# A change to a kernel

A Trainium2 kernel in raw Bass. Each change is traced through the code before it is run; then its result is given, and at the end why.

## The inputs

From the reference program:

~~~python
D_MODEL = 1024
BATCH = 1
SEQ = 256
DEPTH = 2
N_MIXERS = 2
Q_BLOCK = 128
ROPE_THETA = 10000.0
NORM_EPS = 1e-6
DIFF_HEAD_DIM = 64
DIFF_HEADS = D_MODEL // (2 * DIFF_HEAD_DIM)
DIFF_QK_WIDTH = DIFF_HEADS * 2 * DIFF_HEAD_DIM
DIFF_V_DIM = 2 * DIFF_HEAD_DIM
DIFF_V_WIDTH = DIFF_HEADS * DIFF_V_DIM
MLA_NOPE = 128
MLA_ROPE = 64
MLA_QK_DIM = MLA_NOPE + MLA_ROPE
MLA_V = 128
MLA_HEADS = D_MODEL // MLA_V
MLA_Q_LORA = 3 * D_MODEL // 8
MLA_KV_LORA = D_MODEL // 4
MLA_A_WIDTH = MLA_Q_LORA + MLA_KV_LORA + MLA_ROPE
N_GROUPS = 8
EXPERTS_PER_GROUP = 8
N_EXPERTS = N_GROUPS * EXPERTS_PER_GROUP
TOP_K = 2
EXPERT_FF = D_MODEL // 4
DEPTH_2 = 1
HEAD_DIM = 64
N_HEADS_SWA = D_MODEL // (2 * HEAD_DIM)
N_KV_SWA = max(1, N_HEADS_SWA // 4)
N_HEADS_FOX = D_MODEL // (2 * HEAD_DIM)
WINDOW = 128
BLOCK = 128
D_FF = ((8 * D_MODEL // 3 + 127) // 128) * 128
CONV_WIDTH = 3
EPS = 1e-6
NEG = -1e30
Q_A = N_HEADS_SWA * HEAD_DIM
KV_A = N_KV_SWA * HEAD_DIM
F_B = N_HEADS_FOX
def setup_inputs(seed=0):
    out = dict(first_inputs(seed))
    for name, value in second_inputs(seed + 1).items():
        if name != "x":
            out[name + "_2"] = value
    return out
def setup_inputs(seed=0):
    import zlib
    import numpy as np
    out = dict(_drawn_inputs(seed))
    spreads = {}
    factors = {'diff_lambda_k2': 4.106,
     'mla_q_a_norm': 5.603,
     'mla_kv_a_norm': 2.992,
     'mla_q_norm': 7.694,
     'mla_k_norm': 5.313,
     'moe_b_group': 3.882,
     'moe_b_expert': 3.93,
     'b_ada_2': 3.371,
     'g_attn_2': 7.717,
     'b_f_2': 3.42,
     'sinks_2': 170.309,
     'g_mlp_2': 4.803,
     'conv_b_2': 8.0}
    for name, (base, spread) in spreads.items():
        noise = np.random.default_rng([zlib.crc32(name.encode()), seed]).standard_normal(out[name].shape)
        drawn = base * np.exp(spread * noise) if base else spread * noise
        out[name] = __import__('jax').numpy.asarray(drawn.astype(out[name].dtype))
    for name, factor in factors.items():
        out[name] = (out[name] * factor).astype(out[name].dtype)
    return out
~~~

## The kernel

This version passes the check below. Parts that the changes do not touch are left out, as marked.

~~~python
import math
from contextlib import ExitStack
import numpy as np
import concourse.bass as bass
from concourse import mybir
ALU = mybir.AluOpType
ACT = mybir.ActivationFunctionType
F32 = mybir.dt.float32
I32 = mybir.dt.int32
AX = mybir.AxisListType.X
P = 128
S = 256
TT = S // P
D = 1024
# ... lines 15 to 33 left out
MLA_Q, MLA_KV, MLA_QK, NOPE = 384, 256, 192, 128
# ... lines 35 to 38 left out
SPAN = 3 * P
# ... lines 40 to 70 left out
    before = (np.arange(P)[:, None] < np.arange(P)[None, :]).astype(np.float32)
# ... lines 72 to 76 left out
def build(nc, t, out):
    with ExitStack() as ctx:
# ... lines 79 to 88 left out
        def shared(kind, total):
            if kind not in counted_up:
                counted_up[kind] = [ctx.enter_context(nc.semaphore(kind)), 0]
            signal = Signal(*counted_up[kind])
            counted_up[kind][1] += total
            return signal
        X = sb("X", [P, TT, D])
        hn = sb("hn", [P, TT, D])
# ... lines 97 to 102 left out
        stat = sb("stat", [P, 512])
# ... lines 104 to 108 left out
        ident, ones, before = at["ident"], at["ones"], at["before"]
# ... lines 110 to 138 left out
        bank = [ctx.enter_context(nc.psum_tensor(f"bank{i}", [P, NB], F32)) for i in range(8)]
# ... lines 140 to 180 left out
        def norm_stage(tile_ready, gain, shift=None, extra=(), late_root=False):
            st = Stage()
            squares, rooted = shared("norm_squares", TT), shared("norm_rooted", TT)
            scaled = shared("norm_scaled", 0 if late_root else TT)
            turned, out_v, out_a = shared("norm_turned", TT), shared("norm_out_v", TT), shared("norm_out_a", TT)
            ssq, rstd = stat[:, 0:TT], stat[:, 2:2 + TT]
            def square(act, tt):
                tile_ready(act, tt)
                nc.scalar.activation(hn[:, tt, :], X[:, tt, :], ACT.Square,
# ... lines 190 to 196 left out
            def scale(dve, tt):
                tile_ready(dve, tt)
                dve.wait_ge(*rooted(tt + 1))
                nc.vector.tensor_scalar(hn[:, tt, :], X[:, tt, :], rstd[:, tt:tt + 1], None,
                                        ALU.mult).then_inc(scaled.sem, 1)
            def turn(pe, tt):
# ... lines 203 to 206 left out
                rows = X if late_root else hn
# ... lines 208 to 211 left out
            def evac(eng, tt, scalar):
# ... lines 213 to 215 left out
                for k in range(4):
                    c = k + 4 * scalar
                    dst, ps = hT[:, c, tt * P:(tt + 1) * P], bank[4 + 2 * tt + scalar][:, k * P:(k + 1) * P]
                    if scalar:
                        i = nc.scalar.activation(dst, ps, ACT.Identity, scale=gain[:, c:c + 1],
                                                 bias=shift[:, c:c + 1] if shift is not None else 0.0)
                    elif shift is None:
                        i = nc.vector.tensor_scalar(dst, ps, gain[:, c:c + 1], None, ALU.mult)
                    else:
                        i = nc.vector.tensor_scalar(dst, ps, gain[:, c:c + 1], shift[:, c:c + 1], ALU.mult, ALU.add)
# ... lines 226 to 231 left out
            st.square, st.root, st.scale, st.turn, st.evac, st.tile = square, root, scale, turn, evac, tile
# ... lines 233 to 245 left out
        def close_vector(dve, products, norm):
            products.add(dve, 0, 0)
            products.add(dve, 0, 1)
            norm.scale(dve, 0)
# ... lines 250 to 252 left out
            norm.scale(dve, 1)
# ... lines 254 to 270 left out
        def out_stage(blocks, lhs, add_to):
            st = Stage()
            summed, added = shared("block_summed", 2), shared("block_added", 2 * TT)
# ... lines 274 to 296 left out
        def project_stage(name, ready, lhs, blocks, evac, fold=None, sbanks=(0, 1, 2, 3)):
            st = Stage()
            copied = shared("product_copied", TT * len(blocks))
            def ps(n, tt):
# ... lines 301 to 303 left out
            def tensor(pe):
                for n, (w, parts) in enumerate(blocks):
                    if n >= 2:
                        pe.wait_ge(*copied(2 * (n - 1)))
                    total = sum(p[2] for p in parts)
                    for tiles in ([(0,), (1,)] if n == 0 else [(0, 1)]):
# ... lines 310 to 312 left out
                        for u, view, cn, keep in parts:
                            unit_here(pe, u)
                            for tt in tiles:
                                for c in range(cn):
                                    i = nc.tensor.matmul(ps(n, tt)[:, 0:w], lhs(seen + c, tt), view(slot(u))[:, c, :],
# ... lines 318 to 324 left out
            for n, (w, parts) in enumerate(blocks):
# ... lines 326 to 333 left out
            def drain(eng):
                for n, (w, parts) in enumerate(blocks):
                    block_ready(eng, n)
                    for tt in range(TT):
                        evac(eng, n, tt, ps(n, tt)[:, 0:w]).then_inc(copied.sem, 1)
                    if fold:
                        fold(eng, n)
            st.tensor, st.drain, st.copied = tensor, drain, copied
# ... lines 342 to 356 left out
        def turn_stage(name, ready, jobs, scalar_only=False, fill_ready=None, bank0=4):
            st = Stage()
            fills = [jobs[i:i + 2] for i in range(0, len(jobs), 2)]
            by_scalar = [scalar_only or f % 2 == 1 for f in range(len(fills))]
            turned, out_v, out_a = (shared("turn_done", len(fills)), shared("turn_out_v", by_scalar.count(False)),
                                    shared("turn_out_a", by_scalar.count(True)))
            def left(eng, f):
                (eng.wait_ge(*(out_a if by_scalar[f] else out_v)(by_scalar[0:f + 1].count(by_scalar[f]))))
            def tensor(pe):
                ready(pe)
                for f, fill in enumerate(fills):
                    if f >= 2:
                        left(pe, f - 2)
                    if fill_ready:
                        fill_ready(pe, f)
                    for k, (src, w, dst, scale) in enumerate(fill):
                        for tt in range(TT):
                            i = nc.tensor.transpose(bank[bank0 + f % 2][0:w, k * S + tt * P:k * S + (tt + 1) * P],
                                                    src(tt), ident)
                    i.then_inc(turned.sem, 1)
            def evac(eng, scalar):
                for f, fill in enumerate(fills):
                    if by_scalar[f] != scalar:
                        continue
                    eng.wait_ge(*turned(f + 1))
                    for k, (src, w, dst, scale) in enumerate(fill):
                        ps = bank[bank0 + f % 2][0:w, k * S:(k + 1) * S]
                        if scalar and scale is not None:
                            i = nc.scalar.activation(dst, ps, ACT.Identity, scale=scale)
                        elif scalar:
                            i = nc.scalar.activation(dst, ps, ACT.Copy)
                        elif scale is not None:
                            i = nc.vector.tensor_scalar(dst, ps, scale, None, ALU.mult)
                        else:
                            i = nc.vector.tensor_copy(dst, ps)
                    i.then_inc((out_a if scalar else out_v).sem, 1)
            def vector(dve):
                evac(dve, False)
            def scalar(act):
                evac(act, True)
            def done(eng):
                eng.wait_ge(*out_v(by_scalar.count(False)))
                eng.wait_ge(*out_a(by_scalar.count(True)))
            st.tensor, st.vector, st.scalar, st.ready = tensor, vector, scalar, done
            return st
        SC = BC[:, 8192:8192 + 4 * SPAN].rearrange("p (b m s) -> p b m s", b=2, m=2)
        def attention_stage(name, ready, heads, scale, dv_w, bias, filler=None, mix=None, sink=False, squares=None):
# ... lines 404 to 406 left out
            scored, masked, maxed = (shared("head_scored", maps * n), shared("head_masked", maps * n),
                                     shared("head_maxed", n))
            exped, mixed, turned = (shared("head_exped", n), shared("head_mixed", n if mix else 0),
                                    shared("head_turned", n))
            copied, summed, stored = shared("head_copied", n), shared("head_summed", n), shared("head_stored", n)
            nmax = stat[:, 16:24].rearrange("p (b m t) -> p b m t", b=2, m=2)
            den = stat[:, 24:32].rearrange("p (b m t) -> p b m t", b=2, m=2)
            rden = stat[:, 32:40].rearrange("p (b m t) -> p b m t", b=2, m=2)
            dsink = stat[:, 40:44].rearrange("p (b t) -> p b t", b=2)
# ... lines 416 to 420 left out
            def tensor(pe):
                ready(pe)
                def score(h):
                    if h >= 2:
                        pe.wait_ge(*masked(maps * (h - 1)))
                    for m in range(maps):
                        ps = bank[(h % 2) * 2 + m]
                        pairs = heads[h][0][m]
                        for tt, (a, b) in enumerate(ranges):
                            for j, (q, k) in enumerate(pairs):
                                i = nc.tensor.matmul(ps[:, a:b], q(tt), k(0, b - a), start=(j == 0),
                                                     stop=(j == len(pairs) - 1))
                        i.then_inc(scored.sem, 1)
                def turn(h):
                    pe.wait_ge(*(mixed if mix else exped)(h + 1))
                    if h >= 2:
                        pe.wait_ge(*copied(h - 1))
# ... lines 438 to 441 left out
                def sum_v(h):
                    pe.wait_ge(*copied(h + 1))
                    if h >= obanks:
                        pe.wait_ge(*stored(h - obanks + 1))
                    ps = obank(h)
                    v = heads[h][1]
                    p = pT[:, h % 2, :]
                    nc.tensor.matmul(ps[:, 0, :], p[:, 0:P], v(0), start=True, stop=True)
                    nc.tensor.matmul(ps[:, 1, :], p[:, P:2 * P], v(0), start=True, stop=False)
                    nc.tensor.matmul(ps[:, 1, :], p[:, 2 * P:SPAN], v(1), start=False,
# ... lines 452 to 463 left out
            def vector(dve):
                def mask(h):
                    if h >= 2:
                        dve.wait_ge(*turned(h - 1))
                    for m in range(maps):
                        ps = bank[(h % 2) * 2 + m][:, 0:SPAN]
                        b = bias(h, dve)
                        dve.wait_ge(*scored(maps * h + m + 1))
                        nc.vector.scalar_tensor_tensor(out=SC[:, h % 2, m, :], in0=ps, scalar=scale, in1=b,
                                                       op0=ALU.mult, op1=ALU.add).then_inc(masked.sem, 1)
                    dve.wait_ge(*masked(maps * (h + 1)))
                    for m in range(maps):
                        for tt, (a, b) in enumerate(ranges):
# ... lines 477 to 483 left out
                def weigh(h):
# ... lines 485 to 491 left out
                    if mix:
# ... lines 493 to 495 left out
                        for tt, (a, b) in enumerate(ranges):
# ... lines 497 to 500 left out
                def store(h):
                    dve.wait_ge(*summed(h + 1))
                    ps = obank(h)
                    col = dv_w * heads[h][3]
                    for tt in range(TT):
                        i = nc.vector.tensor_scalar(heads[h][2](tt), ps[:, tt, col:col + dv_w],
# ... lines 507 to 516 left out
            def scalar(act):
                def exps(h):
                    act.wait_ge(*maxed(h + 1))
                    for m in range(maps):
                        for tt, (a, b) in enumerate(ranges):
# ... lines 522 to 529 left out
                def copy(h):
# ... lines 531 to 533 left out
                    nc.scalar.activation(pT[:, h % 2, :], bank[4 + h % 2][:, 0:SPAN], ACT.Copy).then_inc(copied.sem, 1)
# ... lines 535 to 552 left out
        def start_sync(sp):
# ... lines 554 to 568 left out
            for k, name in enumerate(("q1", "k1", "q2", "k2")):
# ... lines 570 to 577 left out
            ld(mla_gain[:, 5:6], t["mla_q_norm"][0:1, 0:NOPE].rearrange("a p -> p a"))
            ld(mla_gain[:, 6:7], t["mla_k_norm"][0:1, 0:NOPE].rearrange("a p -> p a"))
# ... lines 580 to 616 left out
        nsink = stat[:, 48:56]
        def fold_rope(which):
            for qk in range(2):
                g = BC[:, 384 + 64 * qk:448 + 64 * qk] if which == 0 else qk_gain[:, qk, NOPE:MLA_QK]
# ... lines 621 to 626 left out
        def setup_scalar(act):
# ... lines 628 to 630 left out
            nc.scalar.activation(csig, ccol, ACT.Exp, scale=-1.0).then_inc(lam_exp.sem, 1)
        def copy_qkv(eng, n, tt, ps):
            n1.have_root(eng)
            return nc.scalar.activation(qkv[:, tt, n * NB:(n + 1) * NB], ps, ACT.Copy, scale=n1.rstd[:, tt:tt + 1])
        p1_sq, p1_ss, p1_rs = shared("head_sq", 8), shared("head_ss", 8), shared("head_rs", 8)
        sq1 = hn[:, 0, :].rearrange("p (b n) -> p b n", b=2)
        rot1 = hn[:, 1, :].rearrange("p (b n) -> p b n", b=2)
        def square_qk(act, n):
            if n >= 4:
                return
            for tt in range(TT):
                j = 2 * n + tt
                act.wait_ge(*p1.copied(j + 1))
# ... lines 644 to 657 left out
        def rope_vector(dve):
            for n in range(4):
                for tt in range(TT):
# ... lines 661 to 663 left out
                    nc.vector.tensor_reduce(stat[:, 64 + 8 * (j % 2):72 + 8 * (j % 2)],
# ... lines 665 to 670 left out
                    r = stat[:, 80 + 8 * (j % 2):88 + 8 * (j % 2)].unsqueeze(2).broadcast_to([P, 8, ROT])
                    dv.done(nc.vector.tensor_tensor(x, t1, r, ALU.mult))
            nc.vector.tensor_copy(stat[:, 8:9], stat[:, 64:65]).then_inc(p1_qk.sem, 1)
        def rope_gpsimd(pool):
            for j in range(8):
                pool.wait_ge(*p1_ss(j + 1))
                a, b = 64 + 8 * (j % 2), 80 + 8 * (j % 2)
                po.done(nc.gpsimd.tensor_scalar(stat[:, 96:104], stat[:, a:a + 8], 1.0 / ROT, EPS, ALU.mult, ALU.add))
                nc.gpsimd.tensor_tensor(stat[:, b:b + 8], stat[:, 96:104], half[:, 0:8], ALU.pow).then_inc(p1_rs.sem, 1)
# ... lines 680 to 686 left out
        t1 = turn_stage("t1", t1_ready, jobs)
        class Conditioning:
            def __init__(self, g0, g1, heads, at_bank):
# ... lines 690 to 693 left out
                self.copied = shared("mod_copied", total)
                self.stored = shared("mod_stored", 16 * total)
# ... lines 696 to 700 left out
            def tensor(self, pe, h):
                for g, c, u in self.jobs[h]:
                    if c == 0 and g > self.g0:
                        pe.wait_ge(*self.copied(g - self.g0))
# ... lines 705 to 709 left out
            def scalar(self, act, h):
                for g, c, u in self.jobs[h]:
# ... lines 712 to 717 left out
                    nc.scalar.activation(modrow[:, :], self.bank[:, :], ACT.Copy).then_inc(self.copied.sem, 1)
                    act.wait_ge(*self.copied(j + 1))
                    act.dma_start(mod_dram[g * UNIT:(g + 1) * UNIT].rearrange("(q n) -> q n", q=4),
                                  modrow[0:P:32, :]).then_inc(self.stored.sem, 16)
            def bank_read(self, eng):
                eng.wait_ge(*self.copied(self.total))
# ... lines 724 to 726 left out
        def diff_head(h):
# ... lines 728 to 730 left out
            return ([part(0), part(1)], lambda kt: qkv[:, kt, 2 * D + h * P:2 * D + (h + 1) * P],
                    lambda tt: hn[:, tt, h * P:(h + 1) * P], 0)
        n_sq, n_rs, n_out = shared("sum_sq", 8), shared("sum_rs", 8), shared("sum_out", 4)
        sub_sq = BC[:, 9728:9728 + TT * P].rearrange("p (t d) -> p t d", t=TT)
        def a1_ready(pe):
            t1.ready(pe)
            pe.wait_ge(*set_up(1))
            pe.wait_ge(*p1.copied(12))
        def sub_squares(act, h):
            if h:
                act.wait_ge(*n_sq(h))
            for tt in range(TT):
                i = nc.scalar.activation(sub_sq[:, tt, :], hn[:, tt, h * P:(h + 1) * P], ACT.Square,
                                         accum_out=stat[:, 64 + 8 * tt + h:65 + 8 * tt + h])
# ... lines 745 to 747 left out
        def sub_vector(dve):
            o = hn[:, :, :].rearrange("p t (h d) -> p t h d", d=P)
            r = stat[:, 80:96].rearrange("p (t h) -> p t h", t=TT)
# ... lines 751 to 755 left out
        def sub_gpsimd(pool):
            for h in range(HEADS):
                pool.wait_ge(*n_sq(h + 1))
                ss = stat[:, 64 + h:80:8]
                po.done(nc.gpsimd.tensor_scalar(ss, ss, 1.0 / P, EPS, ALU.mult, ALU.add))
                nc.gpsimd.tensor_tensor(stat[:, 80 + h:96:8], ss, half[:, 0:TT], ALU.pow).then_inc(n_rs.sem, 1)
        def heads_turned(name, ready, scale=None, fill_ready=None):
            return turn_stage(name, ready, [(lambda tt, c=c: hn[:, tt, c * P:(c + 1) * P], P, hT[:, c, :], scale)
                                            for c in range(DC)], fill_ready=fill_ready)
        t2 = heads_turned("t2", a1.ready, subln, lambda pe, f: pe.wait_ge(*n_out(f + 1)))
        def add_x(tt, n, ps):
            xs = X[:, tt, n * NB:(n + 1) * NB]
            return nc.vector.tensor_tensor(xs, xs, ps, ALU.add)
# ... lines 769 to 771 left out
        def moe(layer, name, x_ready, x_free, filler, after_norm=None):
# ... lines 773 to 776 left out
            table_in, logits, gexp, gexp_in = (shared("table_in", 48), shared("logits", 1), shared("gexp", 2),
                                               shared("gexp_in", 1))
            picked, counted, ranked = shared("picked", 1), shared("counted", 1), shared("ranked", 1)
            rank_spread, ordered = shared("rank_spread", 1), shared("ordered", 1)
            diagonal, replicated, overflow = shared("diagonal", 1), shared("replicated", 1), shared("overflow", 1)
            one_hot, gathered = shared("one_hot", BLOCKS), shared("gathered", BLOCKS)
            tokens_v, tokens_a = shared("tokens_v", BLOCKS), shared("tokens_a", BLOCKS)
            exped, hid_ready, h_turned = (shared("gate_exped", BLOCKS), shared("hid_ready", BLOCKS),
                                          shared("hid_turned", BLOCKS))
            hT_ready, share_ready = shared("hidT_ready", BLOCKS), shared("share_ready", BLOCKS)
            hn_ready = shared("hn_ready", TT)
            rows_v, rows_a, last_share = shared("rows_v", BLOCKS), shared("rows_a", BLOCKS), shared("last_share", 1)
            VSTEPS = 7
            vstep = shared("block_step", VSTEPS * BLOCKS - 2)
            summed, added = shared("moe_summed", 4), shared("moe_added", 4)
# ... lines 792 to 819 left out
            tokens_by_channel = hn[:, :, :].rearrange("p t (c j) -> p t c j", c=DC)
# ... lines 821 to 835 left out
            restart = stat[:, 432:448]
# ... lines 837 to 855 left out
            def tensor(pe):
# ... lines 857 to 890 left out
                def gate_up(cap, weights):
                    for part in range(2):
                        ws = [u.rearrange("p (c f) -> p c f", c=DC) for u in weights[part]]
                        for c in range(DC):
                            for q, u in enumerate(ws):
# ... lines 896 to 903 left out
                def down(cap, weights):
                    ws = [u.rearrange("p (c n) -> p c n", c=2) for u in weights]
                    for nb in range(2):
                        for c in range(2):
                            for q, u in enumerate(ws):
# ... lines 909 to 1197 left out
            def scalar(act):
                for tt in range(TT):
                    act.wait_ge(*nrm.rooted(tt + 1))
                    nc.scalar.activation(tokens_by_channel[:, tt, :, :], X[:, tt, :].rearrange("p (j c) -> p c j", c=DC),
                                         ACT.Copy, scale=nrm.rstd[:, tt:tt + 1]).then_inc(hn_ready.sem, 1)
# ... lines 1203 to 1205 left out
                nc.scalar.activation(stat[:, 9:10], half[:, 0:1], ACT.Copy).then_inc(f_down.sem, 1)
                def tokens(b):
                    act.wait_ge(*gathered(b + 1))
                    for c in range(4, DC):
                        i = nc.scalar.activation(xg[:, c, :], TOKENS[1][:, (c - 4) * P:(c - 3) * P], ACT.Identity,
                                                 scale=gain[:, c:c + 1])
                    i.then_inc(tokens_a.sem, 1)
                def copy_hidden(rows):
                    return nc.scalar.activation(hidT[:, :, 0:rows],
                                                HID[:, 0:2 * P].rearrange("p (c n) -> p c n", c=2)[:, :, 0:rows], ACT.Copy)
                def block(b, m, kind, following, i=None):
                    act.wait_ge(*after_gates(m, kind))
                    nc.scalar.activation(eb[:, 0, :], GATE[:, 0:FF], ACT.Exp, scale=-1.0).then_inc(exped.sem, 1)
                    if i is None and b == 0:
                        filler.scalar(act, 7)
                    act.wait_ge(*h_turned(b + 1))
                    copy_hidden(P).then_inc(hT_ready.sem, 1)
                    if following is not None:
                        tokens(b + 1)
                    act.wait_ge(*after_down(m, kind))
                    nc.scalar.activation(yrow[:, NB:D], SIDE[1][:, :], ACT.Copy).then_inc(rows_a.sem, 1)
                tokens(0)
                first_blocks(block)
                with act.Fori(0, QUADS - 1) as i:
                    block(i + 3, i * 12 + 24, QUAD, QUAD, i)
                block(BLOCKS - 1, 3 * E - 12, QUAD, None)
                act.wait_ge(*overflow(1))
                over = act.value_load(over_i[0:1, 0:1], min_val=0, max_val=S)
                with act.If(over > 0):
                    with act.Fori(0, E * WINDOWS) as n:
                        act.wait_ge(*f_up(n + 1))
                        nc.scalar.activation(eb[0:CAP, 0, :], GATE[0:CAP, 0:FF], ACT.Exp, scale=-1.0).then_inc(f_exp.sem, 1)
                        act.wait_ge(*f_turned(n + 1))
                        copy_hidden(CAP).then_inc(f_hT.sem, 1)
            def sync(sp):
                def load(m, w, expert, i=None):
                    u = base + m
                    s, earlier = units[u][2], units[u][4]
                    if m < RING or i is not None or m >= RING + EXTRA:
                        sp.wait_ge(*unit_done(earlier + 1 if i is None else i * (12 * PER) + (earlier + 1)))
                    expert_src = w[bass.ds(expert, 1), :, :].rearrange("e (p c) n -> p (e c n)", p=P)
                    sp.dma_start(slot(u), expert_src).then_inc(unit_full[s].sem, 16)
                def load_block(m, kind, numbers, parts=(0, 1, 2), i=None):
                    n = kind.experts
                    for part in parts:
                        for q in range(n):
                            load(m + part * n + q, (gate_w, up_w, down_w)[part], numbers[q], i)
                def ordered_block(m, kind, place, i=None):
                    load_block(m, kind, [sp.value_load(order_i[0:1, bass.ds(place + q, 1)] if i is not None else
                                                       order_i[0:1, place + q:place + q + 1], min_val=0, max_val=E - 1)
                                         for q in range(kind.experts)], i=i)
                x_free(sp)
                load_block(12, PAIR, (4, 5), parts=(0, 1))
                load_block(0, QUAD, (0, 1, 2, 3))
                load_block(12, PAIR, (4, 5), parts=(2,))
                sp.wait_ge(*ordered(1))
                ordered_block(18, PAIR, 0)
                with sp.Fori(0, LOOPED) as i:
                    for j in range(PER):
                        ordered_block(24 + 12 * j, QUAD, i * 16 + (2 + 4 * j), i)
                for j in range(2):
                    ordered_block(3 * E - 24 + 12 * j, QUAD, SORTED - 8 + 4 * j)
            def gpsimd(pool):
                x_free(pool)
                pool.dma_start(router_w[:, :, 0:GROUPS],
                               t["moe_w_group"][layer].rearrange("(p c) n -> p c n", c=DC)).then_inc(table_in.sem, 16)
                pool.dma_start(router_w[:, :, GROUPS:],
                               t["moe_w_expert"][layer].rearrange("(p c) n -> p c n", c=DC)).then_inc(table_in.sem, 16)
                pool.dma_start(tables, later["experts"]).then_inc(table_in.sem, 16)
                nrm.root(pool)
                if after_norm:
                    after_norm(pool)
                pool.wait_ge(*overflow(1))
                pool.wait_ge(*rows_v(BLOCKS))
                over = pool.value_load(over_i[0:1, 0:1], min_val=0, max_val=S)
                with pool.If(over > 0):
                    with pool.Fori(0, E) as e:
                        pool.wait_ge(*f_down(e * WINDOWS + 1))
                        for k, w in enumerate((gate_w, up_w, down_w)):
                            pool.dma_start(f_weights[:, k * 2048:(k + 1) * 2048],
                                           w[bass.ds(e, 1), :, :].rearrange("e (p c) n -> p (e c n)", p=P)
                                           ).then_inc(f_full.sem, 16)
            def tile_done(eng, tt):
                eng.wait_ge(*added(2 * (tt + 1)))
            st.tensor, st.vector, st.scalar, st.gpsimd, st.sync = tensor, vector, scalar, gpsimd, sync
            st.product, st.add, st.ready = product, add, tile_done
            return st
        cond2 = Conditioning(1, 2, 8, 1)
        m1_base = len(units)
        m1 = moe(0, "m1", o1.ready, a1.ready, cond2)
        m1_units = (m1_base, m1_base + 3 * E)
        n2 = norm_stage(m1.ready, gains[:, 0, 1, :], late_root=True)
        A_WIDTH = MLA_Q + MLA_KV + ROT
        def copy_a(eng, n, tt, ps):
# ... lines 1300 to 1306 stand in the diff
            act.wait_ge(*pa.copied(2 * k + 2))
            for tt in range(TT):
                nc.scalar.activation(BC[:, k * 1024 + tt * 512:k * 1024 + tt * 512 + b - a], hn[:, tt, a:b], ACT.Square,
                                     accum_out=stat[:, 64 + 2 * k + tt:65 + 2 * k + tt]).then_inc(a_sq.sem, 1)
        pa = project_stage("pa", turned_tile(n2), hT_lhs, square_units(t["mla_w_a"][0], A_WIDTH), copy_a, latent_scalar)
        def latent_gpsimd(pool):
            pool.wait_ge(*pe_zeroed(1))
            for k, (a, b) in enumerate(a_parts):
                pool.wait_ge(*a_sq(2 * k + 2))
# ... lines 1316 to 1343 stand in the diff
        kv_src = t["mla_w_kvb"][0].rearrange("(p c) n -> p c n", c=2)
        kv_blocks = []
        for n in range(2):
            u = plan(lambda a: a.rearrange("p (c n) -> p c n", c=2), kv_src[:, :, n * 1024:(n + 1) * 1024])
            for hf in range(2):
                kv_blocks.append((NB, [(u, lambda a, hf=hf: a.rearrange("p (c n) -> p c n", c=2)[:, :, hf * NB:(hf + 1) * NB],
                                        2, hf == 0)]))
        def q_left(pe, tt):
            pe.wait_ge(*pq.copied(8))
        l_sq, l_ss, l_rs = shared("head_sq", 16), shared("head_ss", 16), shared("head_rs", 16)
        l_pe, l_qk = sem("l_pe"), sem("l_qk")
        l_items = [(x[:, tt, 2 * n:2 * n + 2, :], qk, tt) for qk, x in enumerate((q_l, k_l))
                   for n in range(4) for tt in range(TT)]
        L_HEADS = 2
        l_spare = (hn[:, :, :].rearrange("p t d -> p (t d)"), hT[:, :, :].rearrange("p c s -> p (c s)"))
        def l_squares(j):
            return l_spare[j % 2][:, 0:L_HEADS * MLA_QK].rearrange("p (h d) -> p h d", h=L_HEADS)
        def heads_scalar(act, items):
            for j in items:
                x, qk, tt = l_items[j]
                act.wait_ge(*l_pe(2))
                act.wait_ge(*(pkv if qk else pq).copied(j % 8 // 2 * 2 + 2))
                if j >= 2:
                    act.wait_ge(*l_ss(j - 1))
                nc.scalar.activation(l_squares(j), x, ACT.Square).then_inc(l_sq.sem, 1)
        pkv = project_stage("pkv", q_left, lambda c, tt: cT[:, 3 + c, tt * P:(tt + 1) * P], kv_blocks, copy_kv,
                            lambda act, n: heads_scalar(act, (8 + 2 * n, 9 + 2 * n)))
        def heads_gpsimd(pool):
            for j in range(len(l_items)):
                pool.wait_ge(*l_ss(j + 1))
                a, b, n = 64 + 8 * (j % 2), 80 + 8 * (j % 2), L_HEADS
                mean = stat[:, a + 32:a + 32 + n]
                po.done(nc.gpsimd.tensor_scalar(mean, stat[:, a:a + n], 1.0 / MLA_QK, EPS, ALU.mult, ALU.add))
                nc.gpsimd.tensor_tensor(stat[:, b:b + n], mean, half[:, 0:n], ALU.pow).then_inc(l_rs.sem, 1)
        def heads_vector(dve):
            for tt in range(TT):
                nc.vector.tensor_copy(k_l[:, tt, :, NOPE:], hn[:, tt, MLA_Q + MLA_KV:A_WIDTH].unsqueeze(1)
                                      .broadcast_to([P, HEADS, ROT])).then_inc(l_pe.sem, 1)
            dve.wait_ge(*l_pe(2))
            n = L_HEADS
            t1_, t2_ = (a[:, 1536:1536 + n * ROT].rearrange("p (h d) -> p h d", h=n) for a in l_spare)
            def sums(j):
                dve.wait_ge(*l_sq(j + 1))
                if j >= 2:
                    dve.wait_ge(*l_rs(j - 1))
                nc.vector.tensor_reduce(stat[:, 64 + 8 * (j % 2):64 + 8 * (j % 2) + n], l_squares(j), AX,
                                        ALU.add).then_inc(l_ss.sem, 1)
            for j, (x, qk, tt) in enumerate(l_items):
                if tt == 0:
                    sums(j)
                    sums(j + 1)
                rotate(dve, x[:, :, NOPE:], None, ROT, n, qk, tt, t1_, t2_)
                dve.wait_ge(*l_rs(j + 1))
                r = stat[:, 80 + 8 * (j % 2):80 + 8 * (j % 2) + n].unsqueeze(2)
                nc.vector.tensor_tensor(x[:, :, 0:NOPE], x[:, :, 0:NOPE], r.broadcast_to([P, n, NOPE]), ALU.mult)
                nc.vector.tensor_tensor(x[:, :, NOPE:], t1_, r.broadcast_to([P, n, ROT]),
                                        ALU.mult).then_inc(l_qk.sem, 1)
                dve.wait_ge(*l_qk(j + 1))
        nopeT = BC[:, 0:16 * S].rearrange("p (h k s) -> p h k s", h=HEADS, k=2)
        peT = BC[:, 16 * S:32 * S].rearrange("p (h k s) -> p h k s", h=HEADS, k=2)
        def l_turn(name, x, k, **how):
            jobs = []
            for h in range(HEADS):
                jobs.append((lambda tt, h=h: x[:, tt, h, 0:NOPE], P, nopeT[:, h, k, :], mla_gain[:, 5 + k:6 + k]))
                jobs.append((lambda tt, h=h: x[:, tt, h, NOPE:], ROT, peT[0:ROT, h, k, :], None))
            return turn_stage(name, lambda pe: pe.wait_ge(*l_qk(8 * k + 8)), jobs, **how)
        t4q = l_turn("t4q", q_l, 0, scalar_only=True)
        t4k = l_turn("t4k", k_l, 1, bank0=6)
        def rotary_zero_gpsimd(pool):
            m1.ready(pool, 1)
            pool.wait_ge(*n2.rooted(TT))
            nc.gpsimd.memset(BC[ROT:P, 16 * S:32 * S], 0.0).then_inc(pe_zeroed.sem, 1)
        def l_turned(pe):
            pe.wait_ge(*pe_zeroed(1))
            t4q.ready(pe)
            t4k.ready(pe)
        def latent_head(h):
            pairs = [(lambda tt, x=x: x[:, h, 0, tt * P:(tt + 1) * P], lambda k0, k1, x=x: x[:, h, 1, k0:k1])
                     for x in (nopeT, peT)]
            return ([pairs], lambda kt: v_l[:, kt, h, :], lambda tt: hn[:, tt, h * P:(h + 1) * P], 0)
# ... lines 1424 to 1432 left out
        b_cols = stat[:, 256:288].rearrange("p (k c) -> p k c", k=4)
        MOD = (0, 1, 3, 4)
        def conditioning_gpsimd(pool):
            cond3.ready(pool)
            for k, m in enumerate(MOD):
# ... lines 1438 to 1462 left out
        def copy_z(eng, n, tt, ps):
            return nc.scalar.activation(z[:, tt, z_at[n]:z_at[n] + ps.shape[1]], ps, ACT.Copy)
# ... lines 1465 to 1477 left out
        def channels_tensor(pe):
            for f, u in enumerate(turned_units):
                if f < 4:
                    pe.wait_ge(*pz.copied(4 if f < 2 else 6))
# ... lines 1482 to 1492 left out
        def channels_evac(eng, f):
            eng.wait_ge(*unit_done(turned_units[f] + 1))
            ps = bank[(2 + f) % 4]
            copy = (lambda dst, src: nc.scalar.activation(dst, src, ACT.Copy)) if f % 2 else nc.vector.tensor_copy
            pairs = ps[:, :].rearrange("p (j s) -> p j s", j=2)
            if f == 0:
                for kv in range(2):
                    for side in range(2):
                        i = copy(kT[side * ROT:(side + 1) * ROT, kv, :], ps[kv * ROT:(kv + 1) * ROT, 0:S])
# ... lines 1502 to 1512 left out
        fox = stat[:, 288:288 + 5 * TT * HEADS].rearrange("p (k t h) -> p k t h", k=5, t=TT)
# ... lines 1514 to 1524 left out
        def forget_vector(dve):
            dve.wait_ge(*pz.copied(2))
# ... lines 1527 to 1547 left out
        def forget_scalar(act):
            act.wait_ge(*fx(1))
            nc.scalar.activation(f_abs, f_abs, ACT.Exp, scale=-1.0).then_inc(fx_exp.sem, 1)
# ... lines 1551 to 1571 left out
        def z_ready(pe):
            pe.wait_ge(*q_zeroed(1))
            pe.wait_ge(*pz.copied(6))
# ... lines 1575 to 1577 left out
        def head3(h):
# ... lines 1579 to 1581 left out
            return ([[(lambda tt: qT[:, h, tt * P:(tt + 1) * P], lambda k_a, k_b: kT[:, k0, k_a:k_b])]],
                    lambda kt: z[:, kt, vc:vc + P], lambda tt: hn[:, tt, h * ROT:(h + 1) * ROT], side)
        bias_ready = sem("bias_ready")
        hbias = BC[:, 6656:6656 + 2 * SPAN].rearrange("p (b s) -> p b s", b=2)
        def bias_gpsimd(pool):
            pool.wait_ge(*fx_out(4))
            pool.wait_ge(*table3(48))
            for h in range(2 * HEADS):
# ... lines 1590 to 1597 left out
                for tt, (lo, hi) in enumerate([(0, P), (P, SPAN)]):
# ... lines 1599 to 1620 left out
        def gated(k):
            def add(tt, n, ps):
                xs = X[:, tt, n * NB:(n + 1) * NB]
                product = scratch[k][:, n * NB:(n + 1) * NB]
                dv.done(nc.vector.tensor_tensor(product, ps, gate_rows[k][:, n * NB:(n + 1) * NB], ALU.mult))
# ... lines 1626 to 1694 left out
        def mlp_scalar(act):
            for j in range(PAIRS):
                for h in range(2):
# ... lines 1698 to 1701 left out
                    nc.scalar.activation(raw[:, j % 2, h, :], bank[n % 4][:, :], ACT.Copy).then_inc(raw_copied.sem, 1)
                act.wait_ge(*g_conv(j + 1))
                nc.scalar.activation(ev, yv[:, 0, :, :], ACT.Exp, scale=-1.0).then_inc(g_exp.sem, 1)
        def mlp_vector(dve):
# ... lines 1706 to 1709 left out
            for j in range(PAIRS):
                for h in range(2):
# ... lines 1712 to 1725 left out
                    if h == 0:
                        dve.wait_ge(*raw_used(2 * j + 1))
                        nc.vector.tensor_copy(stat[:, 14:15], stat[:, 64:65]).then_inc(g_conv.sem, 1)
# ... lines 1729 to 1741 left out
        last_sq, last_rs, result = shared("sum_sq", 2), shared("sum_rs", 2), sem("result")
        def last_scalar(act):
            for tt in range(TT):
                act.wait_ge(*out_added(2 * tt + 2))
                nc.scalar.activation(hn[:, tt, :], X[:, tt, :], ACT.Square,
                                     accum_out=stat[:, tt:tt + 1]).then_inc(last_sq.sem, 1)
        def last_gpsimd(pool):
            for tt in range(TT):
                pool.wait_ge(*last_sq(tt + 1))
                r = stat[:, 2 + tt:3 + tt]
                po.done(nc.gpsimd.tensor_scalar(r, stat[:, tt:tt + 1], 1.0 / D, EPS, ALU.mult, ALU.add))
                nc.gpsimd.tensor_tensor(r, r, half[:, 0:1], ALU.pow).then_inc(last_rs.sem, 1)
        def last_scale(dve, tt):
            dve.wait_ge(*out_added(2 * tt + 2))
            dve.wait_ge(*last_rs(tt + 1))
            nc.vector.scalar_tensor_tensor(out=hn[:, tt, :], in0=X[:, tt, :], scalar=stat[:, 2 + tt:3 + tt], in1=g_fin,
# ... lines 1758 to 1761 left out
        def _(sp):
            def load(first, last):
                for u in range(first, last):
                    load_unit(sp, u)
            start_sync(sp)
            load(4, m1_units[0])
            m1.sync(sp)
            load(m1_units[1], m2_units[0])
            m2.sync(sp)
            load(m2_units[1], len(units))
            for tt in range(TT):
                sp.wait_ge(*result(tt + 1))
                sp.dma_start(out[0, tt * P:(tt + 1) * P, :], hn[:, tt, :]).then_inc(final_out.sem, 16)
            sp.wait_ge(*final_out(16 * TT))
        @block.gpsimd
        def _(pool):
            po.eng = pool
            po.done(nc.gpsimd.memset(half[:, :], -0.5))
            n1.root(pool)
            rope_gpsimd(pool)
            sub_gpsimd(pool)
            m1.gpsimd(pool)
            n2.root(pool)
            rotary_zero_gpsimd(pool)
            latent_gpsimd(pool)
            heads_gpsimd(pool)
            m2.gpsimd(pool)
            n3.root(pool)
            q_zero_gpsimd(pool)
            tables_gpsimd(pool)
            bias_gpsimd(pool)
            gate1_gpsimd(pool)
            n4.root(pool)
            gate2_gpsimd(pool)
            last_gpsimd(pool)
        @block.scalar
        def _(act):
            for tt in range(TT):
                n1.square(act, tt)
                n1.evac(act, tt, 1)
            setup_scalar(act)
            p1.drain(act)
            t1.scalar(act)
            a1.scalar(act)
            t2.scalar(act)
            close_scalar(act, m1.norm)
            m1.scalar(act)
            close_scalar(act, n2)
            pa.drain(act)
            t3.scalar(act)
            pq.drain(act)
            pkv.drain(act)
            t4q.scalar(act)
            t4k.scalar(act)
            a2.scalar(act)
            t5.scalar(act)
            close_scalar(act, m2.norm)
            m2.scalar(act)
            close_scalar(act, n3)
            pz.drain(act)
            forget_scalar(act)
            for f in (1, 3, 5):
                channels_evac(act, f)
            a3.scalar(act)
            t7.scalar(act)
            close_scalar(act, n4)
            mlp_scalar(act)
            last_scalar(act)
        @block.vector
        def _(dve):
            dv.eng = dve
            for tt in range(TT):
                n1.evac(dve, tt, 0)
            setup_vector(dve)
            rope_vector(dve)
            t1.vector(dve)
            a1.vector(dve)
            sub_vector(dve)
            t2.vector(dve)
            close_vector_late(dve, o1, m1.norm)
# ... lines 1842 to 1848 stand in the diff
            a2.vector(dve)
            t5.vector(dve)
            close_vector_late(dve, o2, m2.norm)
            m2.vector(dve)
            conditioning_vector(dve)
            close_vector(dve, m2, n3)
            forget_vector(dve)
            a3.vector(dve)
            t7.vector(dve)
            gate_vector(dve, 0)
            close_vector(dve, o3, n4)
            mlp_vector(dve)
        @block.tensor
        def _(pe):
            pe.wait_ge(*first(N_FIRST))
            n1.turn(pe, 0)
            p1.tensor(pe)
            t1.tensor(pe)
            a1.tensor(pe)
            t2.tensor(pe)
            t2.ready(pe)
            close_tensor(pe, o1, m1.norm)
            m1.tensor(pe)
            close_tensor_short(pe, m1, n2)
            pa.tensor(pe)
            t3.tensor(pe)
            pq.tensor(pe)
            pkv.tensor(pe)
            t4q.tensor(pe)
            t4k.tensor(pe)
            a2.tensor(pe)
            t5.tensor(pe)
            t5.ready(pe)
            close_tensor(pe, o2, m2.norm)
            m2.tensor(pe)
            close_tensor_short(pe, m2, n3)
            pz.tensor(pe)
            channels_tensor(pe)
            a3.tensor(pe)
            t7.tensor(pe)
            t7.ready(pe)
            close_tensor(pe, o3, n4)
            mlp_tensor(pe)
INPUTS = ["x", "attn_norm", "ffn_norm", "diff_w_in", "diff_q_norm", "diff_k_norm", "diff_lambda_q1",
          "diff_lambda_k1", "diff_lambda_q2", "diff_lambda_k2", "diff_subln", "diff_w_out", "mla_w_a",
          "mla_q_a_norm", "mla_kv_a_norm", "mla_w_qb", "mla_w_kvb", "mla_q_norm", "mla_k_norm", "mla_w_out",
          "moe_w_group", "moe_b_group", "moe_w_expert", "moe_b_expert", "moe_w_gate", "moe_w_up", "moe_w_down",
          "c_2", "w_ada_2", "b_ada_2", "g_attn_2", "w_in_2", "b_f_2", "sinks_2", "w_out_2", "g_mlp_2", "w_up_2",
          "conv_w_2", "conv_b_2", "w_down_2", "g_final_2"]
def kernel(**inputs):
    import concourse.bacc as bacc
    from concourse.bass_utils import run_bass_kernel_spmd
    nc = bacc.Bacc("TRN2", target_bir_lowering=False, num_devices=1)
    arrays, tensors = {}, {}
    for name in INPUTS:
        a = np.ascontiguousarray(inputs[name])
        arrays["in_" + name] = a
        tensors[name] = nc.dram_tensor("in_" + name, a.shape, mybir.dt.from_np(a.dtype), kind="ExternalInput").ap()
    arrays["in_constants"] = shape_constants()
    tensors["constants"] = nc.dram_tensor("in_constants", arrays["in_constants"].shape, F32,
                                          kind="ExternalInput").ap()
    out = nc.dram_tensor("out_0", (1, S, D), F32, kind="ExternalOutput").ap()
    build(nc, tensors, out)
    r = run_bass_kernel_spmd(nc, [arrays], core_ids=[0])
    return r.results[0]["out_0"]
~~~

## The check

Each version is built for the chip and then run in the instruction-level simulator with its race detector on. The run must end, and the outputs must be finite and agree with the reference within bounds. A version can fail by a data race, a semaphore race, a deadlock, NaN or inf, wrong values, a read of memory that it has not written, or a refusal by the build. The simulator fills memory that was never written with NaN and refuses most reads of bytes that still belong to an earlier tile.

## Change 1, to the kernel above

~~~diff
--- before.py
+++ after.py
@@ -1300,7 +1300,7 @@
             n2.have_root(eng)
             return nc.scalar.activation(hn[:, tt, n * NB:n * NB + ps.shape[1]], ps, ACT.Copy, scale=n2.rstd[:, tt:tt + 1])
         pe_zeroed = sem("pe_zeroed")
-        a_sq, a_rs, a_scaled = shared("sum_sq", 4), shared("sum_rs", 2), shared("sum_out", 2)
+        a_sq, a_rs = shared("sum_sq", 4), shared("sum_rs", 2)
         a_parts = [(0, MLA_Q), (MLA_Q, MLA_Q + MLA_KV)]
         def latent_scalar(act, k):
             a, b = a_parts[k]
@@ -1316,28 +1316,25 @@
                 r = stat[:, 72 + 2 * k:74 + 2 * k]
                 po.done(nc.gpsimd.tensor_scalar(r, stat[:, 64 + 2 * k:66 + 2 * k], 1.0 / (b - a), EPS, ALU.mult, ALU.add))
                 nc.gpsimd.tensor_tensor(r, r, half[:, 0:TT], ALU.pow).then_inc(a_rs.sem, 1)
-        def latent_vector(dve):
-            for k, (a, b) in enumerate(a_parts):
-                dve.wait_ge(*a_rs(k + 1))
-                for tt in range(TT):
-                    i = nc.vector.tensor_scalar(hn[:, tt, a:b], hn[:, tt, a:b], stat[:, 72 + 2 * k + tt:73 + 2 * k + tt],
-                                                None, ALU.mult)
-                i.then_inc(a_scaled.sem, 1)
         cT = BC[:, 8192:8192 + 5 * S].rearrange("p (c s) -> p c s", c=5)
-        t3 = turn_stage("t3", lambda pe: pe.wait_ge(*a_scaled(1)),
+        t3 = turn_stage("t3", lambda pe: pe.wait_ge(*pa.copied(2)),
                         [(lambda tt, c=c: hn[:, tt, c:MLA_Q:3], P, cT[:, c, :], mla_gain[:, c:c + 1]) for c in range(3)] +
                         [(lambda tt, c=c: hn[:, tt, MLA_Q + c:MLA_Q + MLA_KV:2], P, cT[:, 3 + c, :],
                           mla_gain[:, 3 + c:4 + c]) for c in range(2)],
-                        fill_ready=lambda pe, f: pe.wait_ge(*a_scaled(1 if f == 0 else 2)))
+                        fill_ready=lambda pe, f: pe.wait_ge(*pa.copied(2 if f == 0 else 4)))
         q_l = A[:, 0:3072].rearrange("p (t h d) -> p t h d", t=TT, h=HEADS)
         k_l = A[:, 3072:6144].rearrange("p (t h d) -> p t h d", t=TT, h=HEADS)
         v_l = A[:, 6144:8192].rearrange("p (t h d) -> p t h d", t=TT, h=HEADS)
         def copy_q(eng, n, tt, ps):
-            return nc.scalar.activation(q_l[:, tt, 2 * n:2 * n + 2, :], ps.rearrange("p (h d) -> p h d", h=2), ACT.Copy)
+            eng.wait_ge(*a_rs(1))
+            return nc.scalar.activation(q_l[:, tt, 2 * n:2 * n + 2, :], ps.rearrange("p (h d) -> p h d", h=2), ACT.Copy,
+                                        scale=stat[:, 72 + tt:73 + tt])
         def copy_kv(eng, n, tt, ps):
             kv = ps.rearrange("p (h d) -> p h d", h=2)
-            nc.scalar.activation(k_l[:, tt, 2 * n:2 * n + 2, 0:NOPE], kv[:, :, 0:NOPE], ACT.Copy)
-            return nc.scalar.activation(v_l[:, tt, 2 * n:2 * n + 2, :], kv[:, :, NOPE:], ACT.Copy)
+            eng.wait_ge(*a_rs(2))
+            r = stat[:, 74 + tt:75 + tt]
+            nc.scalar.activation(k_l[:, tt, 2 * n:2 * n + 2, 0:NOPE], kv[:, :, 0:NOPE], ACT.Copy, scale=r)
+            return nc.scalar.activation(v_l[:, tt, 2 * n:2 * n + 2, :], kv[:, :, NOPE:], ACT.Copy, scale=r)
         pq = project_stage("pq", lambda pe, tt: t3.ready(pe), lambda c, tt: cT[:, c, tt * P:(tt + 1) * P],
                            square_units(t["mla_w_qb"][0], 1536, kc=3, per=3, nb=2 * MLA_QK), copy_q,
                            lambda act, n: heads_scalar(act, (2 * n, 2 * n + 1)))
@@ -1842,7 +1839,6 @@
             m1.vector(dve)
             close_vector_late(dve, m1, n2)
             fold_rope(1)
-            latent_vector(dve)
             t3.vector(dve)
             heads_vector(dve)
             t4k.vector(dve)
~~~

### Trace

1. Hunks in order.
 - Hunk 1 drops `a_scaled`, a range of 2 on the shared semaphore `sum_out`.
 - Hunk 2 deletes `latent_vector` (VectorE: wait `a_rs`, scale `hn[:, tt, a:b]`, increment `a_scaled`).
 - t3's waits become `pa.copied(2)` and `pa.copied(4)`.
 - `copy_q` gains a wait `a_rs(1)` and `scale=stat[:, 72 + tt:73 + tt]`. `copy_kv` gains `a_rs(2)` and `scale=stat[:, 74 + tt:75 + tt]`, both on ScalarE.
 - Hunk 3 removes the `latent_vector(dve)` call.

2. Does the algebra hold? The old order scaled each token row of the latent, transposed, applied the channel gain `mla_gain`, then multiplied by weights. A per-token factor commutes with the channel gain and the product. Product rows are tokens, so a [P,1] scale per partition for tile `tt` is the right shape. The Q part uses k=0 (72:74) and the KV part k=1 (74:76), matching `r = stat[:, 72 + 2 * k:74 + 2 * k]`. The rotary part `hn[:, tt, 640:704]` was never scaled. Algebra agrees.

3. Do t3's new waits cover its reads? A_WIDTH is 384+256+64 = 704, so assuming the 512-column split that `copy_a`'s `n * NB` indexing implies, block 0 is 0:512 and block 1 is 512:704, two copies each. Fill 0 reads channels 0:384 for c=0,1, covered by count 2. Fill 1 holds c=2 and the first KV job, which reaches 640, covered by count 4. Fill 2 also waits for 4. The increments sit on the copies into `hn`, so the transposes read finished bytes. t3 uses banks 4 and 5, as before.

4. Removed waits. VectorE no longer waits on `a_rs(1)`, `a_rs(2)`. Next on its queue is `t3.vector`, fills 0 and 2, waiting `turned(1)` and `turned(3)`. `turned(3)` follows TensorE's wait on `pa.copied(4)`, so the later `tensor_copy` from `hn[:, tt, 640:704]` is ordered after its producer.

5. Does VectorE's `t1_` clobber `hn` while ScalarE's latent Square still reads? `t1_` is flat 1536:1664, that is `hn[:, 1, 512:640]`, inside KV tile 1. `rotate` for j=0 follows `sums(0)`, which waits `l_sq(1)`. That increment is on a ScalarE instruction issued after all four latent squares, and the Trainium skill's ScalarE queue is strict FIFO. The TensorE transposes of that region precede the pq matmuls behind `pq.copied(2)`. `dve.wait_ge(*l_sq(j + 1))` closes it.

6. Can the new waits deadlock? `a_rs(1)` needs GpSimd to see `pe_zeroed(1)` and `a_sq(2)`. The squares are issued by `latent_scalar` in `pa.drain`, before `pq.drain`. GpSimd's `latent_gpsimd` precedes `heads_gpsimd` and waits on nothing from pq. No cycle. Removing the `sum_out` range would shift any later bases of both producers and waiters together; `n_out` was reserved earlier.

7. Lifetime of the new operand. Formerly `stat[:, 72:76]` was last read by `latent_vector`, before VectorE entered `heads_vector`. Now it must survive all four pq blocks (columns 72:74) and all four pkv blocks (74:76). Who else writes columns 72:74? In `heads_vector`, `sums(j)` does `nc.vector.tensor_reduce(stat[:, 64 + 8 * (j % 2):64 + 8 * (j % 2) + n], ...)` with n = L_HEADS = 2. Even j writes 64:66, and odd j writes 72:74. That is exactly the Q latent rstd.

8. Run the first trips. Block 0 on ScalarE: `copy_q(0,0)` reads column 72, `copy_q(0,1)` reads 73, both behind `a_rs(1)`. Then the fold `heads_scalar` with items (0, 1) waits `l_pe(2)` and `pq.copied(2)`, squares item 0 and item 1, giving `l_sq` 1 and 2. VectorE, j=0: `sums(0)` writes 64:66 after `l_sq(1)`; `sums(1)` writes 72:74 after `l_sq(2)`, since j<2 adds no wait.
 Block 1 on ScalarE: `block_ready(eng, 1)` is in omitted lines, but it concerns the product; nothing printed makes it wait on `l_ss`. `copy_q(1,0)` waits only `a_rs(1)`, long satisfied, and reads column 72. The `l_ss(j - 1)` wait for j=2 appears in the fold after both copies. Conversely `sums(1)` waits nothing issued after block 0's squares. The VectorE write of 72:74 and the ScalarE reads of 72 and 73 in block 1 are unordered.

9. Could TensorE supply an order? pq's wait for block n>=2 is `copied(2 * (n - 1))`, a count from ScalarE. Block 1 has no wait tied to VectorE beyond `t3.ready`, and that falls before `heads_vector`. No printed edge orders the pair.

10. Middle and last trips. After block 1, item 2's square waits `l_ss(1)` and item 3's waits `l_ss(2)`, so `sums(1)` is complete. Block 2's copies then certainly read columns 72 and 73 holding sums of squares for two heads of item 1, not the rstd. Blocks 2 and 3 of Q are thus wrongly scaled. The per-head norm of Q would cancel most of a positive per-token factor up to EPS, so the numerical harm may be smaller than it looks. Later `sums(3)` (waits `l_sq(4)`) again races with block 2's copies, and so on to block 3.

11. KV scale. Columns 74:76 are touched by none of `sums` (64:66, 72:74), `mean` (96:98, 104:106) or the pow output (80:82, 88:90). `copy_kv` keeps its scale, with `a_rs(2)` closing the producer side.

12. Legality: `activation` Copy with a [P,1] scale already appears in `copy_a`. All PSUM reads stay on ScalarE.

13. Weighing. Waits, algebra, t3 and the KV path hold. The Q scale in `stat[:, 72:74]` is now read through pq while `heads_vector` reuses those columns. The first conflict is `copy_q(1, ·)` against `sums(1)`, which no semaphore orders on any schedule, so the race detector is expected to report it ahead of any comparison. Wrong values are the second possibility, weakened by the following norm.

Verdict before the run: it fails with a data race (chance of passing: 4 in 100).

### Result

The version failed with a data race.

~~~text
RaceCondition: Single-core race (core 0)
READ(stat) without proper synchronization with prior op WRITE(stat) which is DVE instruction #558, but this READ is only synchronized with DVE instructions through #556.
Prior Instruction I-3878 : DVE TensorReduce wait:S[head_sq]>=10 out=[dt.float32@stat_set+72:[[512, 128], [1, 2]]] in=[dt.float32@hT_set:[[2048, 128], [192, 2], [1, 192]]] op=AluOpType.add axis=AxisListType.X  update:S[head_ss]++1
Current Instruction I-2530 : ACT Activation wait:S[sum_rs]>=9 out=[dt.float32@A_set+384:[[8192, 128], [1, 384]]] in=[dt.float32@bank2_set:[[512, 128], [1, 384]], 0, dt.float32@stat_set+72:[[512, 128], [1, 1]], 0] func=ActivationFunctionType.Copy  update:S[product_copied]++1
~~~

## Trying a fix

Step 8 found it. DVE `TensorReduce`, waiting for `head_sq` 10, writes columns 72:74; the ACT copy into `A` at 384, from `bank2`, waits only for `sum_rs` 9 and reads column 72. The Q factors need columns that `sums` never writes: 76:78. The KV factors in 74:76 can stay.

~~~diff
--- before.py
+++ after.py
@@ -1314,5 +1314,5 @@
             for k, (a, b) in enumerate(a_parts):
                 pool.wait_ge(*a_sq(2 * k + 2))
-                r = stat[:, 72 + 2 * k:74 + 2 * k]
+                r = stat[:, 76 - 2 * k:78 - 2 * k]
                 po.done(nc.gpsimd.tensor_scalar(r, stat[:, 64 + 2 * k:66 + 2 * k], 1.0 / (b - a), EPS, ALU.mult, ALU.add))
                 nc.gpsimd.tensor_tensor(r, r, half[:, 0:TT], ALU.pow).then_inc(a_rs.sem, 1)
@@ -1329,5 +1329,5 @@
             eng.wait_ge(*a_rs(1))
             return nc.scalar.activation(q_l[:, tt, 2 * n:2 * n + 2, :], ps.rearrange("p (h d) -> p h d", h=2), ACT.Copy,
-                                        scale=stat[:, 72 + tt:73 + tt])
+                                        scale=stat[:, 76 + tt:77 + tt])
         def copy_kv(eng, n, tt, ps):
             kv = ps.rearrange("p (h d) -> p h d", h=2)
~~~

The Q factors land in 76:78 and the KV factors stay in 74:76. During the head norms `sums` writes 64:66 and 72:74, the power results lie in 80:82 and 88:90, and the means in 96:98 and 104:106, so nothing printed overlaps. Counts and waits are unchanged. The risk is a left-out use of columns 76:78, or a second race, from the removed VectorE waits, that this one hid; the printed edges speak against both. Chance of passing: 88 in 100.

The patched version passed the check.

The run confirms that with the Q factors in columns 76:78 the check reports no race and the values agree; the patched version was not run on a chip. The patch cures the fault, adds no wait and gives up nothing of the change. The KV factors needed no move, and the printed lines show no other place to mend. Columns 76:78 were chosen from printed lines only, so a left-out use of them was a risk taken.

## Why change 1 failed

The rule comes from the code and the message: a read needs order against the next overwrite of its bytes, and a wait for the producer gives none. Before the change, `latent_vector` read 72:76 on VectorE ahead of `heads_vector`, so the values were dead when `sums` reused the columns.

On a chip the overwrite is real: block 2's Q copies follow `l_ss(2)` and so take sums for a scale. The per-head norm of Q cancels a positive per-token factor except through EPS, so harm to the output is unclear and not run.

The trace in hindsight. Steps 7 and 8 decided it.

Step 10 is false where it says that block 2's copies "certainly read" the sums "of item 1". `sums(3)` needs `l_sq(4)` and `l_rs(2)`, both reachable before those copies, so item 3's sums are possible too, as the step's own later sentence on `sums(3)` implies. That the root is already lost there holds.

Step 12 is false where it says that "All PSUM reads stay on ScalarE": that holds for `copy_q` and `copy_kv`, but `t3.vector` reads fills 0 and 2 from PSUM on VectorE, before the change and after it.

Step 8 named the left-out `block_ready` and took it to add no order with VectorE, and step 3 assumed the 512-column split; the failing run bears out the missing order in block 1. The patched version keeps the t3 waits, the added waits and the KV scale in 74:76, and it passes. In the simulator that bears out step 3 on coverage, step 6 on deadlock and step 11 on the KV columns.

To carry over. When the read of a scratch value is moved to a later instruction, list every other write that can reach its columns before the last new read is done, with the arithmetic of indices such as `64 + 8 * (j % 2)`. Each such write must be ordered before the value is written or after that read, or the value and that write must be kept in different columns, as in the patch.
